# A change to a kernel

A Trainium2 kernel in raw Bass. Each change is traced through the code before it is run; then its result is given, and at the end why.

## The inputs

From the reference program:

~~~python
D_MODEL = 1024
BATCH = 1
SEQ = 256
DEPTH = 2
GRID_W = 64
CTX_LEN = 256
HEAD_DIM = 64
EPS = 1e-6
NEG = -1e30
FOURIER_WIDTH = D_MODEL // 2
FOURIER_GROUPS = 4
FOURIER_GROUP_CH = FOURIER_WIDTH // FOURIER_GROUPS
WIN_Q_HEADS = (D_MODEL // 2) // HEAD_DIM
WIN_KV_HEADS = 2
WIN_RADIUS = 128
WIN_BLOCK = 128
EV_IN_WIDTH = FOURIER_WIDTH + (WIN_Q_HEADS + 2 * WIN_KV_HEADS) * HEAD_DIM
EV_OUT_WIDTH = FOURIER_WIDTH + WIN_Q_HEADS * HEAD_DIM
NA_HEADS = D_MODEL // HEAD_DIM
NA_KH = 8
NA_KW = 16
ROPE_THETA = 10000.0
ROPE_FREQS = HEAD_DIM // 4
D_FF = ((8 * D_MODEL // 3 + 255) // 256) * 256
N_EVEN = (DEPTH + 1) // 2
N_ODD = DEPTH // 2
DEPTH_2 = 1
N_META = 16
D_HY = 512
HY_GROUPS = 8
HY_SHORT = 3
HY_EMB = 33
HY_BANDS = (HY_EMB - 1) // 2
HY_FFN = 64
HY_TARGET = 1e-2
HY_DECAY_HI = 0.3
HY_DECAY_LO = 1.5
D_RG = 1024
RG_HEADS = 8
RG_HEAD_DIM = D_RG // RG_HEADS
RG_CONV = 4
RG_C = 8.0
PEER_HEADS = 8
N_KEYS = 128
N_EXPERTS = N_KEYS * N_KEYS
D_KEY = 256
def setup_inputs(seed=0):
    out = dict(first_inputs(seed))
    for name, value in second_inputs(seed + 1).items():
        if name != "x":
            out[name + "_2"] = value
    return out
def setup_inputs(seed=0):
    import zlib
    import numpy as np
    out = dict(_drawn_inputs(seed))
    spreads = {}
    factors = {'norm1_g': 5.924,
     'norm2_g': 3.662,
     'ev_q_norm': 8.0,
     'ev_k_norm': 8.0,
     'ev_sink': 8.0,
     'od_q_norm': 8.0,
     'od_k_norm': 8.0,
     'od_rel_bias': 8.0,
     'g_final_2': 24.985,
     'b_gate_2': 54.832,
     'hy_freq_2': 37.477,
     'rg_gate_b_2': 200.0,
     'g_ffn_2': 200.0,
     'meta_2': 8.0,
     'g_mix_2': 8.0,
     'hy_conv_b_2': 8.0,
     'hy_w1_2': 2.699,
     'hy_b1_2': 2.699,
     'hy_w2_2': 2.814,
     'hy_b2_2': 3.702,
     'hy_w3_2': 2.704,
     'hy_b3_2': 3.581,
     'rg_conv_b_2': 64.0,
     'rg_gate_w_2': 18.192,
     'rg_lambda_2': 60.672}
    for name, (base, spread) in spreads.items():
        noise = np.random.default_rng([zlib.crc32(name.encode()), seed]).standard_normal(out[name].shape)
        drawn = base * np.exp(spread * noise) if base else spread * noise
        out[name] = __import__('jax').numpy.asarray(drawn.astype(out[name].dtype))
    for name, factor in factors.items():
        out[name] = (out[name] * factor).astype(out[name].dtype)
    return out
~~~

## The kernel

This version passes the check below. Parts that the changes do not touch are left out, as marked.

~~~python
from contextlib import ExitStack
import numpy as np
import concourse.bass as bass
from concourse import mybir
F32 = mybir.dt.float32
F32R = mybir.dt.float32r
U32 = mybir.dt.uint32
ALU = mybir.AluOpType
ACT = mybir.ActivationFunctionType
AX = mybir.AxisListType.X
P = 128
D = 1024
DC = D // P
L = 256
C = 256
T = L + C
QT = L // P
FF = 2816
FC = FF // P
HD = 64
# ... lines 21 to 34 left out
AHEAD = 37
EXTRA = 12
DONE = AHEAD + EXTRA
# ... lines 38 to 42 left out
PARTS = 3
# ... lines 44 to 62 left out
ORD = {}
# ... lines 64 to 67 left out
    ORD[_name] = _n[_k]
# ... lines 69 to 155 left out
Y0 = 0
# ... lines 157 to 186 left out
UNITS = 32
# ... lines 188 to 196 left out
def build(nc, t, out):
    with ExitStack() as ctx:
        small_zone = ctx.enter_context(nc.sbuf_tensor("small_zone", [P, NSMALL], F32))
        ring = ctx.enter_context(nc.sbuf_tensor("weight_ring", [P, RING * 1024], F32))
        with nc.sbuf_tensor("main_zone", [P, TAIL0], F32) as main_zone:
            with nc.sbuf_tensor("tail_zone", [P, SMALL0 - TAIL0], F32) as tail_zone:
                with nc.sbuf_tensor("second_rows", [P, 16 * P], F32) as second_rows:
                    pass
        ROUNDED = [(0, 6 * HY), (INV0, 2 * GROUPS * L + 3 * HY), (UT0, 6 * HY), (UTAB0, 5 * GW)]
        with ExitStack() as places:
            at, rounded_zones = 0, []
            for n, (lo, size) in enumerate(ROUNDED):
                if lo > at:
                    places.enter_context(nc.sbuf_tensor(f"between_rounded{n}", [P, lo - at], F32))
                rounded_zones.append((lo, size, places.enter_context(nc.sbuf_tensor(f"rounded{n}", [P, size], F32R))))
                at = lo + size
        with nc.sbuf_tensor("residual_place", [P, H0], F32):
            with nc.sbuf_tensor("act_parts", [P, 2 * DC * T], F32R) as act_parts:
                with nc.sbuf_tensor("ffn_hidden_parts", [P, 2 * FC * T], F32R) as ffn_hidden_parts:
                    with nc.sbuf_tensor("first_w_parts", [P, PARTS * 2 * 1024], F32R) as first_w_parts:
                        pass
                with nc.sbuf_tensor("even_rows_place", [P, OUTP0 - P0], F32):
                    with nc.sbuf_tensor("out_w_parts", [P, PARTS * 2 * 1024], F32R) as out_w_parts:
                        pass
        with nc.sbuf_tensor("attended_place", [P, P0], F32):
            with nc.sbuf_tensor("unused_query_columns", [P, DC * T], F32R) as unused_query_columns:
                pass
        with nc.sbuf_tensor("queries_place", [P, QPARTA0], F32):
            with nc.sbuf_tensor("query_w_parts0", [P, 2048], F32R) as query_w_parts0:
                with nc.sbuf_tensor("keys_ranks_place", [P, QPARTB0 - QPARTA0 - 2048], F32):
                    with nc.sbuf_tensor("query_w_parts1", [P, 2048], F32R) as query_w_parts1:
                        with nc.sbuf_tensor("expert_inputs_place", [P, QPARTD0 - QPARTB0 - 2048], F32):
                            with nc.sbuf_tensor("ahead_w_parts0", [P, 2048], F32R) as ahead_w_parts0:
                                pass
        with nc.sbuf_tensor("rows_ahead_place", [P, EARLY0], F32):
            with nc.sbuf_tensor("early_parts", [P, 2 * DC * L], F32R) as early_parts:
                pass
        with nc.sbuf_tensor("conv_rows_place", [P, YRP0], F32):
            with nc.sbuf_tensor("yr_parts", [P, 2 * RC * L], F32R) as yr_parts:
                with nc.sbuf_tensor("gate_rows_place", [P, MGP0 - YRP0 - 2 * RC * L], F32):
                    with nc.sbuf_tensor("merge_parts", [P, 2 * DC * L], F32R) as merge_parts:
                        pass
        with nc.sbuf_tensor("mixer_rows_place", [P, NP0], F32):
            with nc.sbuf_tensor("n0_parts", [P, 2 * DC * LT], F32R) as n0_parts:
                with nc.sbuf_tensor("mixer_gates_place", [P, PARTA0 - NP0 - 2 * DC * LT], F32):
                    with nc.sbuf_tensor("mix_w_parts0", [P, 2048], F32R) as mix_w_parts0:
                        with nc.sbuf_tensor("filter_place", [P, PARTB0 - PARTA0 - 2048], F32):
                            with nc.sbuf_tensor("mix_w_parts2", [P, 2048], F32R) as mix_w_parts2:
                                with nc.sbuf_tensor("residual_rows_place", [P, PARTC0 - PARTB0 - 2048], F32):
                                    with nc.sbuf_tensor("mix_w_parts1", [P, 2048], F32R) as mix_w_parts1:
                                        pass
        ctx.enter_context(nc.sbuf_tensor("gates_place", [P, TAIL0], F32))
        n2_parts = ctx.enter_context(nc.sbuf_tensor("n2_parts", [P, 2 * DC * L], F32R))
        w_parts = ctx.enter_context(nc.sbuf_tensor("w_parts", [P, PARTS * 2 * 1024], F32R))
# ... lines 251 to 257 left out
        mwp = [w[:, :].rearrange("p (h n) -> p h n", h=2) for w in (mix_w_parts2, mix_w_parts0, mix_w_parts1)]
        turn = ORD["wq"] % PARTS
        query_parts = {name: [[first, query_w_parts1, mix_w_parts1][(r - turn) % PARTS][:, :].rearrange("p (h n) -> p h n", h=2)
                              for r in range(PARTS)] for name, first in (("wq", query_w_parts0), ("peer0", ahead_w_parts0))}
        n0p = n0_parts[:, :].rearrange("p (h c n) -> p h c n", h=2, c=DC)
        yrp = yr_parts[:, :].rearrange("p (h c n) -> p h c n", h=2, c=RC)
# ... lines 264 to 270 stand in the diff
        def sem(name):
            return ctx.enter_context(nc.semaphore(name))
        def view(at, *dims, parts=P):
            n = int(np.prod(dims))
            if at >= SMALL0:
                v = small_zone[0:parts, at - SMALL0:at - SMALL0 + n]
            elif at >= TAIL0:
                assert at + n <= SMALL0
                v = tail_zone[0:parts, at - TAIL0:at - TAIL0 + n]
            else:
                assert at + n <= TAIL0
                v = main_zone[0:parts, at:at + n]
            if len(dims) == 2:
                return v.rearrange("p (a b) -> p a b", a=dims[0])
            if len(dims) == 3:
                return v.rearrange("p (a b c) -> p a b c", a=dims[0], b=dims[1])
            if len(dims) == 4:
                return v.rearrange("p (a b c d) -> p a b c d", a=dims[0], b=dims[1], c=dims[2])
            return v
# ... lines 290 to 417 left out
        gate_psum = sem("expert_gates_summed")
        gate_copied = sem("expert_gates_copied")
# ... lines 420 to 423 left out
        seeded = sem("residual_in_sum")
# ... lines 425 to 428 left out
        gate_kept = sem("later_gates_copied")
        parts_begun = sem("expert_blocks_begun")
        w_hi = sem("weight_high_parts")
        w_lo = sem("weight_low_parts")
# ... lines 433 to 436 left out
        half_sum = sem("expert_halves_added")
        gelu_ready = sem("expert_gelu_ready")
        ea_ready = sem("expert_activations_ready")
        ev_used = sem("expert_activations_used")
        acc_ready = sem("expert_sum_ready")
# ... lines 442 to 447 stand in the diff
        X = view(X0, DC, T)
        H = view(H0, DC, T)
        HR = view(HR0, DC, LT)
        N2 = view(N20, DC, L)
        raw = view(P0, DC, T)
# ... lines 453 to 463 left out
        GA = view(GA0, 2, 2, DC, 2)
# ... lines 465 to 489 left out
        mask_e = view(MASKE0, QT, T)
        bias = [[view(BIAS0 + (2 * qt + g) * 8 * L, 8, L) for g in range(2)] for qt in range(QT)]
        mask_o = view(MASKO0, QT, L)
        stat = view(ST0, 4, 2 * UNITS)
# ... lines 494 to 496 left out
        def keys_of(l, qt):
            return T if l == 1 or qt < QT else C
# ... lines 499 to 509 left out
        def _(sp):
            def load(s):
                sp.dma_start(slot(s), t["stream"][s, :, :]).then_inc(landed[PLACE[s]], 16)
            for s in range(RING):
                load(s)
            def release(s):
                last = LAST[s]
                split, n, name, i = KIND[last]
                if KIND[s][2] == "peer" and FIRST + EXTRA <= KIND[s][3] < FIRST + EXTRA + HALF:
                    return ea_ready, FIRST + (KIND[s][3] - FIRST - EXTRA + 1) * (1024 // L)
                if split:
                    return w_lo, n + 1
# ... lines 522 to 529 left out
            while s < NSLOTS:
# ... lines 531 to 535 left out
                if run < 2 * RING or LAST[s] != s - RING:
                    sp.wait_ge(sem_, v)
                    load(s)
                    s += 1
                    continue
                with sp.Fori(0, run // RING) as i:
                    for j in range(RING):
                        sp.wait_ge(sem_, i * RING + (v + j))
# ... lines 544 to 552 stand in the diff
            def weights(s, i=None):
                v = 16 * LOADS[s]
                pe.wait_ge(landed[PLACE[s]], v if i is None else i * 16 + v)
                return slot(s).rearrange("p (k m) -> p k m", k=8)
            def bank_of(n, i=None):
                if n >= LB:
# ... lines 559 to 703 left out
            def v_by_token(h):
# ... lines 705 to 709 left out
                for kb in range(4):
                    wb = split_block(ORD["od_in"] + 16 + 4 * h + kb).rearrange("p h (a k) m -> p h a (k m)", a=2)
                    for kk in range(2):
                        c = 2 * kb + kk
                        for tt, b in enumerate(VBANKS[h]):
                            for n, (hw, hx) in enumerate(TERMS):
                                mm = pe.matmul(bank[b][:, :], fin[:, hx, c, tt * P:(tt + 1) * P], wb[:, hw, kk, :],
                                               start=(c == 0 and n == 0), stop=(c == DC - 1 and n == 2))
                                if kk == 0 and tt == 0 and n == 0:
                                    mm.then_inc(parts_begun, 1)
# ... lines 720 to 972 left out
            def w_out2_first():
                wb = [split_block(ORD["w_out2"] + j, None, mwp) for j in range(2)]
                o = [bank_of(TILE["w_out2"] + j) for j in range(2)]
                for k in range(DC):
                    pe.wait_ge(mg_split, k + 1)
                    for j in range(2):
                        for n, (hw, hx) in enumerate(TERMS):
                            mm = pe.matmul(o[j][:, 0:L], wb[j][:, hw, k, :], mgp[:, hx, k, :],
                                           start=(k == 0 and n == 0), stop=(k == DC - 1 and n == 2))
                            if n == 0 and (j, k) in ((0, 0), (1, DC - 1)):
                                mm.then_inc(parts_begun, 1)
                        if k == DC - 1:
                            mm.then_inc(tile_ready, 1)
            def w_out2_tile(j):
                wb = split_block(ORD["w_out2"] + j, None, mwp)
                o = bank_of(TILE["w_out2"] + j)
                for k in range(DC):
                    for n, (hw, hx) in enumerate(TERMS):
                        mm = pe.matmul(o[:, 0:L], wb[:, hw, k, :], mgp[:, hx, k, :],
                                       start=(k == 0 and n == 0), stop=(k == DC - 1 and n == 2))
                        if k == 0 and n == 0:
                            mm.then_inc(parts_begun, 1)
# ... lines 995 to 1063 left out
            def query_first():
                wb = [split_block(ORD["wq"] + j, None, query_parts["wq"]) for j in range(2)]
                o = [bank_of(TILE["wq"] + j) for j in range(2)]
                for k in range(DC):
                    pe.wait_ge(early_split, k + 1)
                    for j in range(2):
                        for n, (hw, hx) in enumerate(TERMS):
                            mm = pe.matmul(o[j][:, 0:L], wb[j][:, hw, k, :], early[:, hx, k, :],
                                           start=(k == 0 and n == 0), stop=(k == DC - 1 and n == 2))
                            if n == 0 and (j, k) in ((0, 0), (1, DC - 1)):
                                mm.then_inc(parts_begun, 1)
# ... lines 1075 to 1082 left out
            def query_tile(name, j, rows=n2p, first=False):
                wb = split_block(ORD[name] + j, None, query_parts[name])
                o = bank_of(TILE[name] + j)
                for k in range(DC):
                    if first:
                        pe.wait_ge(normed, DC * 5 + k + 1)
                    for n, (hw, hx) in enumerate(TERMS):
                        mm = pe.matmul(o[:, 0:L], wb[:, hw, k, :], rows[:, hx, k, :],
                                       start=(k == 0 and n == 0), stop=(k == DC - 1 and n == 2))
                        if k == 0 and n == 0:
                            mm.then_inc(parts_begun, 1)
# ... lines 1094 to 1120 left out
            def gate_tokens(q):
# ... lines 1122 to 1124 left out
                if q >= 2:
                    pe.wait_ge(gate_copied, q - 1)
# ... lines 1127 to 1133 left out
                mm.then_inc(gate_psum, 1)
            pe.wait_ge(ks_copied, 8)
            acc = [bank[4 + n] for n in range(4)]
            def seed(n):
                for j in range(4):
                    c, tt = (n % 2) * 4 + j, n // 2
                    mm = pe.matmul(acc[n][:, j * P:(j + 1) * P], HR[:, c, META + tt * P:META + (tt + 1) * P], ident,
                                   start=(j == 0), stop=False, skip_group_check=True)
                mm.then_inc(seeded, 1)
# ... lines 1143 to 1155 left out
            pe.wait_ge(gate_copied, L // 8)
            B = ORD["peer"]
            def up(e, b, i=None):
                pe.wait_ge(w_lo, B + b + 1 if i is None else i * RING + (B + b + 1))
                w = wp[(B + b) % PARTS].rearrange("p h (k m) -> p h k m", k=DC)
                o = bank[e % 3]
                def high_product(k):
                    return pe.matmul(o[:, :], w[:, 0, k, :], n2p[:, :, k, :], start=(k == 0), stop=(k == DC - 1))
                def low_product(k):
                    return pe.matmul(o[:, 0:L], w[:, 1, k, :], n2p[:, 0, k, :], start=False, stop=False)
                high_product(0).then_inc(parts_begun, 1)
                low_product(0)
                for k in range(1, DC):
# ... lines 1169 to 1174 stand in the diff
                for n in range(4):
                    for m, (ha, hw) in enumerate(TERMS):
                        mm = pe.matmul(acc[n][:, :], ap_[:, e % 3, ha, (n // 2) * P:(n // 2 + 1) * P],
                                       wp[(B + b) % PARTS][:, hw, (n % 2) * 512:(n % 2 + 1) * 512], start=False,
                                       stop=(last and m == 2), skip_group_check=True)
                        if n == 0 and m == 0:
                            mm.then_inc(parts_begun, 1)
                    if last:
# ... lines 1183 to 1189 stand in the diff
            up(DONE + 1, DONE + 1)
            for e in range(DONE, DONE + 3):
                up(e + 2, up_block(e + 2))
                spread(e, spread_block(e))
            with pe.Fori(1, ROUNDS) as i:
                for e in range(DONE, DONE + 3):
                    up(e + 2, up_block(e + 2), i)
                    spread(e, spread_block(e), i)
            for e in range(DONE + 3 * ROUNDS, KEYS):
# ... lines 1199 to 1202 left out
        def _(act):
            links = [0]
            def link(ins):
                links[0] += 1
                ins.then_inc(act_chain, 1)
                act.wait_ge(act_chain, links[0])
            def square(k, c):
                if c == DC - 1:
                    act.activation(stat[:, 3, 0:1], ones[:, 0:1], ACT.Sqrt)
# ... lines 1212 to 1217 left out
            def ada_copy(phase):
                act.wait_ge(ada_rows, phase + 1)
                for half in range(2):
                    act.activation(ada_sums[phase][:, half, :], bank[ADA_BANKS[phase][half]][:, :],
                                   ACT.Copy).then_inc(ada_rows_copied, 1)
            def norm(k):
# ... lines 1224 to 1229 left out
                act.activation(rstd[:, 0:w], bank[6][:, 0:w], ACT.Sqrt, bias=small("eps"), scale=1.0 / D).then_inc(std_ready, 1)
                if k == 2:
                    high("od_in", PARTS - 1, begun=False)
                if k == 4:
                    high_mix(1)
                if k == 5:
                    act.wait_ge(rstd_spread, 6)
                    act.activation(rstd_rows, bank[5][:, 0:L], ACT.Copy).then_inc(rstd_kept, 1)
# ... lines 1238 to 1241 left out
                for c in range(DC):
                    act.wait_ge(scaled_ready, DC * k + c + 1)
                    if k >= 4:
                        act.activation([n0p, n2p][k - 4][:, 0, c, :], d["out"][:, c, :], ACT.Copy).then_inc(fin_hi, 1)
# ... lines 1246 to 1250 left out
                    for a, b, s in halves(d["n"]):
                        shift = MOD[:, d["layer"], 24 * d["which"] + c, s:s + 1]
                        if k == 0:
                            last = act.activation(fin[:, 0, c, a:b], raw[:, c, a:b], ACT.Identity, bias=shift,
                                                  scale=GA[:, 0, 0, c, s:s + 1])
# ... lines 1256 to 1261 left out
            def project_in(l, name, j, first):
# ... lines 1263 to 1271 left out
                act.activation(projections[l][:, j, 0:n], b[:, 0:n], ACT.Copy).then_inc(tile_free, 1)
                if j + PARTS < dict(STREAM)[name]:
                    high(name, j + PARTS)
            def qk_root(l, j):
# ... lines 1276 to 1280 left out
                act.activation(view(r_at, w), bank[4 + n % 2][:, 0:w], ACT.Sqrt, bias=small("eps"),
                               scale=1.0 / HD).then_inc(qk_std, 1)
            def v_copy():
                act.wait_ge(qk_ready, 1)
                act.wait_ge(vt_ready, 1)
                act.activation(V[0][:, :, 0, :], bank[2][:, :].rearrange("p (k n) -> p k n", k=4), ACT.Copy).then_inc(vt_copied, 1)
            def v_rows_out(h):
                for tt, b in enumerate(VBANKS[h]):
                    act.wait_ge(v_rows, 4 * h + tt + 1)
                    act.activation(V[1][:, tt, 4 * h:4 * h + 4, :], bank[b][:, :].rearrange("p (a n) -> p a n", a=4),
                                   ACT.Copy).then_inc(vt_copied, 1)
            def attention(l):
                u0 = l * PAIRS
                us = pairs(l)
                for i in range(PAIRS + 2):
# ... lines 1296 to 1301 left out
                    if i < PAIRS:
                        n = keys_of(l, us[i][1])
                        for half in range(2):
# ... lines 1305 to 1307 left out
                            act.activation(e, e, ACT.Exp, bias=stat[:, 1, u:u + 1], accum_out=stat[:, 2, u:u + 1]).then_inc(exp_ready, 1)
                    j = i - 2
                    if 0 <= j < PAIRS:
                        n = keys_of(l, us[j][1]) // P
                        for half in range(2):
# ... lines 1313 to 1315 left out
                            act.activation(att_pt[:, j % 2, half, 0:n], bank[2 + half][:, 0:n * P].rearrange("p (k n) -> p k n", k=n),
                                           ACT.Copy).then_inc(pt_copied, 1)
            def high(name, b, i=None, parts=None, begun=True):
                s, n = SLOT[name] + b, ORD[name] + b
                v = 16 * LOADS[s]
                act.wait_ge(landed[PLACE[s]], v if i is None else i * 16 + v)
                if n >= PARTS and begun:
                    act.wait_ge(parts_begun, n - PARTS + 2 if i is None else i * RING + (n - PARTS + 2))
                parts = fwp if parts is None else parts
                act.activation(parts[n % PARTS][:, 0, :], slot(s), ACT.Copy).then_inc(w_hi, 1)
            def high_out(b):
                s, n = SLOT["od_out"] + b, ORD["od_out"] + b
                act.wait_ge(landed[PLACE[s]], 16 * LOADS[s])
                if b >= PARTS:
                    act.wait_ge(parts_begun, n - PARTS + 2)
                act.activation(odp[n % PARTS][:, 0], slot(s).rearrange("p (k m) -> p k m", k=DC), ACT.Copy).then_inc(w_hi, 1)
# ... lines 1332 to 1378 left out
            sp = view(SP0, 6, 16)
            act.activation(sp[:, 1, :], sp[:, 0, :], ACT.Exp).then_inc(lam_exp, 1)
# ... lines 1381 to 1450 left out
            def decays(d, between):
# ... lines 1452 to 1454 left out
                act.activation(RG, RG, ACT.Exp, scale=-1.0).then_inc(decay_ready, 1)
# ... lines 1456 to 1463 left out
            def dft_copy(g):
                act.wait_ge(dft_ready, g + 1)
                act.activation(kspec[:, g, :], bank[4 + g % 2][:, :], ACT.Copy).then_inc(dft_copied, 1)
# ... lines 1467 to 1500 left out
            act.activation(yrp[:, 0], view(HFW0, RC, LT)[:, :, META:LT], ACT.Copy).then_inc(yr_hi, 1)
            split2(41, 44)
            middle_taps(range(4))
            def output_high(n):
                act.wait_ge(y_full, n + 1)
                act.activation(y_parts[INPUT_GROUPS[n]][0],
                               view([YT0, YT0 + HY, YT1, YT1 + HY, YT0 + 2 * HY][n], HY), ACT.Copy).then_inc(y_hi, 1)
            for m in range(DC):
                if m == 6:
                    for tt in range(3):
                        act.wait_ge(ut_ready, tt + 1)
                        rows = P if tt < 2 else 96
                        act.activation(u_hi[tt][0:rows], bank[[6, 7, 3][tt]][0:rows, :], ACT.Copy).then_inc(ut_hi, 1)
# ... lines 1514 to 1516 left out
                act.activation(MG[:, m, :], p[:, 0:L], ACT.Copy).then_inc(tile_free, 1)
# ... lines 1518 to 1521 left out
            for m in range(DC):
# ... lines 1523 to 1525 left out
                act.activation(mgp[:, 0, m, :], MG[:, m, :], ACT.Copy).then_inc(mg_hi, 1)
            for c in range(DC):
# ... lines 1528 to 1532 left out
                act.activation(early[:, 0, c, :], HR[:, c, META:LT], ACT.Identity, scale=par("gffn", c)).then_inc(early_hi, 1)
# ... lines 1534 to 1538 left out
            def key_scores(g):
                for tt in range(QT):
                    n = QT * g + tt
                    act.wait_ge(ks_ready, n + 1)
                    act.activation(s[:, tt, g, :], bank[4 + n % 2][:, :], ACT.Copy).then_inc(ks_copied, 1)
            for j in range(16):
                if j >= EARLY_QUERIES:
                    evacuated(act, "wq", EARLY_QUERIES)
                    b = tile("wq", j)
                    act.activation(q[:, j, :], b[:, 0:L], ACT.Copy).then_inc(tile_free, 1)
# ... lines 1549 to 1556 left out
            for e in range(AHEAD):
# ... lines 1558 to 1563 left out
                if e + PARTS < AHEAD:
                    high("peer0", e + PARTS, None, query_parts["peer0"])
            for n, at in enumerate((E1T0, E2T0, GT0)):
                act.wait_ge(picks_t, n + 1)
                act.activation(view(at, L), bank[n][:, 0:L], ACT.Copy).then_inc(picks_copied, 1)
            act.wait_ge(picks_copied, 3)
            for src, at in ((E1T0, NE1T0), (GT0, NGT0)):
                act.activation(view(at, L), view(src, L), ACT.Copy, scale=-1.0).then_inc(negated, 1)
# ... lines 1572 to 1575 left out
            def first_rows(q):
                if q >= 2:
                    act.wait_ge(gate_psum, q - 1)
# ... lines 1579 to 1584 left out
                for m in range(OWNP - OWN1):
                    j = 8 * q + OWN1 + m
                    last = act.activation(rows[:, m, :], rows[:, m, :], ACT.Relu, bias=gt[:, j:j + 1], scale=ngt[:, j:j + 1])
                last.then_inc(oh1_act, 1)
            def gates_out(q):
                act.wait_ge(gate_psum, q + 1)
                act.activation(later[:, 8 * q:8 * q + 8, :],
                               twins[q % 2][:, :].rearrange("p (t e) -> p t e", t=8)[:, :, AHEAD:], ACT.Copy).then_inc(gate_kept, 1)
# ... lines 1593 to 1595 left out
            act.wait_ge(w_lo, ORD["peer0"] + AHEAD)
            for q in range(L // 8 + 1):
                if q >= 2:
                    gates_out(q - 2)
# ... lines 1600 to 1604 left out
            def copy_half(e, i=None):
                n = e + 1 - DONE
                act.wait_ge(eu_ready, n if i is None else i * 3 + n)
                act.activation(view(HALF0 + e % 3 * L, L), bank[e % 3][:, L:2 * L], ACT.Copy).then_inc(half_copied, 1)
            def gelu(e, i=None):
                n = e + 1 - DONE
# ... lines 1611 to 1621 stand in the diff
            for e in range(DONE, DONE + 3):
                high("peer", up_block(e + 2), None, wp)
                copy_half(e + 1)
                high("peer", spread_block(e), None, wp)
                gelu(e + 1)
            with act.Fori(1, ROUNDS) as i:
                for e in range(DONE, DONE + 3):
                    high("peer", up_block(e + 2), i, wp)
                    copy_half(e + 1, i)
                    high("peer", spread_block(e), i, wp)
                    gelu(e + 1, i)
            for e in range(DONE + 3 * ROUNDS, KEYS):
                if e + 2 < KEYS:
                    high("peer", up_block(e + 2), None, wp)
                if e + 1 < KEYS:
                    copy_half(e + 1)
                high("peer", spread_block(e), None, wp)
                if e + 1 < KEYS:
                    gelu(e + 1)
            act.activation(stat[:, 3, 0:1], ones[:, 0:1], ACT.Sqrt)
            def final_root(tt):
                act.wait_ge(yvar_ready, tt + 1)
                act.activation(stat[:, 1, tt:tt + 1], stat[:, 1, tt:tt + 1], ACT.Sqrt, bias=small("eps"),
                               scale=1.0 / D).then_inc(ystd_ready, 1)
# ... lines 1646 to 1653 stand in the diff
            def link(ins):
                links[0] += 1
                ins.then_inc(dve_chain, 1)
                dve.wait_ge(dve_chain, links[0])
            def ts(o, a, s1, s2, op0, op1=None):
                if op1 is None:
                    return dve.tensor_scalar(o, a, s1, None, op0)
                return dve.tensor_scalar(o, a, s1, s2, op0, op1)
            def stt(o, a, s, b, op0, op1):
                return dve.scalar_tensor_tensor(out=o, in0=a, scalar=s, in1=b, op0=op0, op1=op1)
            def tt_(o, a, b, op):
                return dve.tensor_tensor(o, a, b, op)
            def first_mods(h):
# ... lines 1667 to 1670 left out
                link(ts(GA[:, 0, 0, c], MOD[:, 0, 8 + 4 * h:12 + 4 * h, :], 1.0, None, ALU.add))
                g = view(PAR0 + PAR["n1g"], DC, 1)[:, c].broadcast_to([P, 4, 2])
                tt_(GA[:, 0, 0, c], GA[:, 0, 0, c], g, ALU.mult).then_inc(mods_ready, 1)
            def first_norm():
                w = T // 4
                dve.wait_ge(std_ready, 1)
                dve.reciprocal(rstd[:, 0:w], rstd[:, 0:w]).then_inc(rstd_ready, 1)
# ... lines 1678 to 1681 left out
                low("ev_in", 0)
# ... lines 1683 to 1689 left out
                for c in range(DC):
                    dve.wait_ge(mods_ready, c // 4 + 1)
                    for a, b, s in halves(T):
                        last = ts(full[:, c, a:b], raw[:, c, a:b], GA[:, 0, 0, c, s:s + 1], MOD[:, 0, c, s:s + 1], ALU.mult, ALU.add)
# ... lines 1694 to 1696 left out
                    if c == 4:
                        low("ev_in", 1)
# ... lines 1699 to 1709 left out
            def norm(k):
# ... lines 1711 to 1714 left out
                dve.reciprocal(rstd[:, 0:w], rstd[:, 0:w]).then_inc(rstd_ready, 1)
# ... lines 1716 to 1778 left out
            def attention(l):
                u0 = l * PAIRS
                us = pairs(l)
                if l == 1:
                    evacuated(dve, "od_in", 16)
                    dve.wait_ge(w_lo, ORD["od_in"] + 24)
                for i in range(PAIRS + 3):
                    if i < PAIRS:
# ... lines 1787 to 1790 left out
                        for half in range(2):
# ... lines 1792 to 1808 left out
                            dve.tensor_reduce(stat[:, 1, u:u + 1], s[:, 0:n + (l == 0)], AX, ALU.max, negate=True).then_inc(rowmax_ready, 1)
                    j = i - 1
                    if 0 <= j < PAIRS:
                        for half in range(2):
                            u = 2 * (u0 + j) + half
                            dve.wait_ge(exp_ready, u + 1)
                            dve.reciprocal(stat[:, 3, u:u + 1], stat[:, 2, u:u + 1]).then_inc(rsum_ready, 1)
# ... lines 1816 to 1842 left out
            def low(name, b, i=None, parts=None):
                s, n = SLOT[name] + b, ORD[name] + b
                dve.wait_ge(w_hi, n + 1 if i is None else i * RING + (n + 1))
                parts = fwp if parts is None else parts
                tt_(parts[n % PARTS][:, 1, :], slot(s), parts[n % PARTS][:, 0, :].bitcast(F32),
                    ALU.subtract).then_inc(w_lo, 1)
# ... lines 1849 to 1887 left out
            def softplus():
                sp = view(SP0, 6, 16)
# ... lines 1890 to 1927 left out
            sp = view(SP0, 6, 16)
# ... lines 1929 to 2152 left out
            def last_norm():
                dve.wait_ge(std_ready, 6)
                dve.reciprocal(rstd[:, 0:L // 4], rstd[:, 0:L // 4]).then_inc(rstd_ready, 1)
# ... lines 2156 to 2159 left out
                for c in range(DC):
# ... lines 2161 to 2164 left out
                    stt(N2[:, c, :], HR[:, c, META:LT], par("gffn", c), rstd_rows, ALU.mult, ALU.mult).then_inc(scaled_ready, 1)
# ... lines 2166 to 2212 left out
            for g in range(PH // 2):
                dve.wait_ge(ks_copied, QT * (g + 1))
# ... lines 2215 to 2260 left out
            def gate_ahead(h, i=None):
                if i is None and h == 1:
                    dve.wait_ge(gate_psum, L // 8)
# ... lines 2264 to 2267 left out
                tt_(a, twins[h][:, :].rearrange("p (t e) -> p t e", t=8)[:, :, 0:AHEAD], a, ALU.mult).then_inc(gate_copied, 1)
            def rows(i=None):
                def col(v, j, n=1):
                    return v[:, j:j + n] if i is None else v[:, bass.ds(i * 16 + j, n)]
                for g in range(2):
                    if i is not None:
                        dve.wait_ge(gate_psum, i * 2 + (g - 1))
                    tt_(one2[:, 8 * g:8 * g + 8, :], col(e2, 8 * g, 8).unsqueeze(2).broadcast_to([P, 8, P]),
                        keys.unsqueeze(1).broadcast_to([P, 8, P]), ALU.is_equal).then_inc(oh2, 1)
                    for j in range(8 * g, 8 * g + OWN1):
                        ts(one1[:, j, :], keys, col(e1, j), col(gt, j), ALU.is_equal, ALU.mult).then_inc(oh1, 1)
# ... lines 2279 to 2285 left out
            dve.wait_ge(gate_copied, L // 8)
            s0 = SLOT["peer"]
            def gated(e):
                x = e - FIRST
                if 0 <= x < EXTRA:
                    a = kept[x]
                    dve.wait_ge(extra_gated, x + 1)
                else:
                    a = gates[:, e if x < 0 else e - EXTRA, :]
                if e >= 3:
                    dve.wait_ge(ev_used, e - 2)
                dve.tensor_copy(ap_[:, e % 3, 0, :], a).then_inc(a_hi, 1)
                dve.wait_ge(a_hi, e + 1)
                tt_(ap_[:, e % 3, 1, :], a, ap_[:, e % 3, 0, :].bitcast(F32), ALU.subtract).then_inc(ea_ready, 1)
            def add_halves(e, i=None):
                n = e + 1 - DONE
# ... lines 2302 to 2304 left out
            def activate(e, i=None):
                p = bank[e % 3][:, 0:L]
                n = e + 1 - DONE
# ... lines 2308 to 2310 left out
                tt_(p.unsqueeze(2), p.unsqueeze(2), g, ALU.mult).then_inc(a_full, 1)
                dve.wait_ge(a_full, n if i is None else i * 3 + n)
                if i is not None:
                    dve.wait_ge(ev_used, i * 3 + (e - 2))
                elif e >= 3:
                    dve.wait_ge(ev_used, e - 2)
# ... lines 2317 to 2323 stand in the diff
            for b in range(DONE, DONE + 2):
                low("peer", b, None, wp)
            add_halves(DONE)
            activate(DONE)
            for e in range(DONE, DONE + 3):
                low("peer", up_block(e + 2), None, wp)
                add_halves(e + 1)
                low("peer", spread_block(e), None, wp)
                activate(e + 1)
            with dve.Fori(1, ROUNDS) as i:
                for e in range(DONE, DONE + 3):
                    low("peer", up_block(e + 2), i, wp)
                    add_halves(e + 1, i)
                    low("peer", spread_block(e), i, wp)
                    activate(e + 1, i)
            for e in range(DONE + 3 * ROUNDS, KEYS):
                if e + 2 < KEYS:
                    low("peer", up_block(e + 2), None, wp)
                if e + 1 < KEYS:
                    add_halves(e + 1)
                low("peer", spread_block(e), None, wp)
                if e + 1 < KEYS:
                    activate(e + 1)
            dve.wait_ge(gfinal_in, 16)
            y, gf = view(Y0, QT, 2, 512), view(GF0, 2, 512)
            def final_mean(tt):
# ... lines 2350 to 2365 stand in the diff
            pool.dma_start(view(PAR0, NPAR), t["params"][:, :]).then_inc(params_in, 16)
            pool.dma_start(X[:, :, 0:L], t["xT"].rearrange("(c p) n -> p c n", p=P)).then_inc(x_in, 16)
            pool.dma_start(X[:, :, L:T], t["ctxT"].rearrange("(c p) n -> p c n", p=P)).then_inc(x_in, 16)
            pool.wait_ge(ada_rows, 1)
            pool.dma_start(view(DFTE0, 1280), t["dft_even"][:, :]).then_inc(even_in, 16)
            pool.dma_start(view(MASKE0, QT * T), t["mask_even"][:, :]).then_inc(even_in, 16)
# ... lines 2372 to 2378 left out
            def attention(l):
                for i, (pair, qt) in enumerate(pairs(l)):
# ... lines 2381 to 2387 left out
                    for half in range(2):
# ... lines 2389 to 2391 left out
                        pool.tensor_scalar(e, e, stat[:, 3, u:u + 1], 1.0, ALU.mult, ALU.mult).then_inc(probs_ready, 1)
# ... lines 2393 to 2395 left out
            pool.dma_start(view(MASKO0, QT * L), t["mask_odd"][:, :]).then_inc(bias_in, 16)
            for qt in range(QT):
# ... lines 2398 to 2403 left out
            for qt in range(QT):
# ... lines 2405 to 2424 left out
            def low(name, b):
                s, n = SLOT[name] + b, ORD[name] + b
                pool.wait_ge(w_hi, n + 1)
                w = query_parts[name][n % PARTS]
                pool.tensor_tensor(w[:, 1, :], slot(s), w[:, 0, :].bitcast(F32), ALU.subtract).then_inc(w_lo, 1)
            pool.wait_ge(w_lo, ORD["wq"])
# ... lines 2431 to 2437 left out
            def stage(slot, j, i=None):
# ... lines 2439 to 2455 left out
            with pool.Fori(1, L // 16) as i:
                for g in range(2):
                    pool.wait_ge(gate_psum, i * 2 + (g - 1))
# ... lines 2459 to 2465 left out
            for x in range(EXTRA):
                if x:
                    pool.wait_ge(ev_used, x)
                a = kept[x].unsqueeze(2)
                pool.tensor_tensor(a, a, later[:, :, x:x + 1], ALU.mult).then_inc(extra_gated, 1)
            pool.wait_ge(ea_ready, KEYS)
            pool.dma_start(view(GF0, D), t["g_final"].rearrange("(a n) -> a n", a=1).broadcast_to([P, D])).then_inc(gfinal_in, 16)
def tables():
# ... lines 2474 to 2499 left out
    scale = 1 / np.sqrt(P * L)
# ... lines 2501 to 2528 left out
    tt = np.linspace(0, 1, LT, dtype=f)
# ... lines 2530 to 2627 left out
~~~

## The check

Each version is built for the chip and then run in the instruction-level simulator with its race detector on. The run must end, and the outputs must be finite and agree with the reference within bounds. A version can fail by a data race, a semaphore race, a deadlock, NaN or inf, wrong values, a read of memory that it has not written, or a refusal by the build. The simulator fills memory that was never written with NaN and refuses most reads of bytes that still belong to an earlier tile. The race detector takes semaphore waits and drains, with what follows from them, as order. Queue order serves between TensorE's matmuls and transposes, except in the row-tile case below; on another engine it does not order a compute instruction's write after an earlier compute instruction's read, whatever the distance. It also counts as data races, when nothing orders them, two engines on one PSUM bank and 32-partition quadrant, reads included; two matmuls from different row tiles of one tiling mode into one bank and quadrant; and two Pool instructions in which different Q7 cores both read or both write the same 16 partitions, the cores being counted from each operand's start partition. A wait on an engine's compute instruction covers its earlier compute instructions. Most reads of SBUF or PSUM bytes last written under another tensor's name are refused, padding included.

## Change 1, to the kernel above

~~~diff
--- before.py
+++ after.py
@@ -264,7 +264,8 @@
         mgp = merge_parts[:, :].rearrange("p (h c n) -> p h c n", h=2, c=DC)
         early = early_parts[:, :].rearrange("p (h c n) -> p h c n", h=2, c=DC)
         n2p = n2_parts[:, :].rearrange("p (h c n) -> p h c n", h=2, c=DC)
-        wp = [w_parts[:, r * 2048:(r + 1) * 2048].rearrange("p (h n) -> p h n", h=2) for r in range(PARTS)]
+        wp = [w_parts[:, r * 2048:(r + 1) * 2048].rearrange("p (h n) -> p h n", h=2)
+              for r in [(n - ORD["peer"]) % PARTS for n in range(PARTS)]]
         ap_ = a_parts[:, :].rearrange("p (r h n) -> p r h n", r=3, h=2)
         twins = [ctx.enter_context(nc.psum_tensor(f"banks{2 * i}", [P, 1024], F32)) for i in range(4)]
         bank = [twins[i // 2][:, i % 2 * 512:(i % 2 + 1) * 512] for i in range(8)]
@@ -442,6 +443,9 @@
         ysq_ready = sem("final_squares_ready")
         yvar_ready = sem("final_var_ready")
         ystd_ready = sem("final_std_ready")
+        y_gained = sem("final_rows_times_gain")
+        yscale_ready = sem("final_factor_ready")
+        scaled_out = sem("third_quarter_of_rows_scaled")
         out_ready = sem("out_ready")
         out_done = sem("out_done")
         FOUR = view(FOUR0, 4, T)
@@ -544,9 +548,11 @@
                         src = t["stream"][bass.ds(i * RING + (s + j), 1), :, :].rearrange("a p n -> p (a n)")
                         sp.dma_start(slot(s + j), src).then_inc(landed[PLACE[s + j]], 16)
                 s += run // RING * RING
-            for tt in range(QT):
-                sp.wait_ge(out_ready, tt + 1)
-                sp.dma_start(out[0, tt * P:(tt + 1) * P, :], view(Y0 + tt * D, D)).then_inc(out_done, 16)
+            sp.wait_ge(out_ready, 2)
+            sp.wait_ge(scaled_out, 1)
+            sp.dma_start(out[0, P:2 * P, :], view(Y0 + D, D)).then_inc(out_done, 16)
+            sp.wait_ge(out_ready, 3)
+            sp.dma_start(out[0, 0:P, :], view(Y0, D)).then_inc(out_done, 16)
             sp.wait_ge(out_done, 16 * QT)
         @block.tensor
         def _(pe):
@@ -1169,6 +1175,20 @@
                     low_product(k)
                     mm = high_product(k)
                 mm.then_inc(eu_ready, 1)
+            def first_spread():
+                pe.wait_ge(ea_ready, 1)
+                pe.wait_ge(w_hi, B + 1)
+                for stage in (((0, 0), (1, 0)), ((0, 1),)):
+                    if stage == ((0, 1),):
+                        pe.wait_ge(w_lo, B + 1)
+                    for n in range(4):
+                        for ha, hw in stage:
+                            mm = pe.matmul(acc[n][:, :], ap_[:, 0, ha, (n // 2) * P:(n // 2 + 1) * P],
+                                           wp[B % PARTS][:, hw, (n % 2) * 512:(n % 2 + 1) * 512], start=False,
+                                           stop=False, skip_group_check=True)
+                            if n == 0 and (ha, hw) == (0, 0):
+                                mm.then_inc(parts_begun, 1)
+                mm.then_inc(ev_used, 1)
             def spread(e, b, i=None, last=False):
                 pe.wait_ge(ea_ready, e + 1 if i is None else i * 3 + (e + 1))
                 pe.wait_ge(w_lo, B + b + 1 if i is None else i * RING + (B + b + 1))
@@ -1183,7 +1203,8 @@
                         mm.then_inc(acc_ready, 1)
                 if not last:
                     mm.then_inc(ev_used, 1)
-            for e in range(DONE):
+            first_spread()
+            for e in range(1, DONE):
                 spread(e, e)
             pe.wait_ge(gate_kept, L // 8)
             up(DONE, DONE)
@@ -1611,11 +1632,14 @@
                 act.wait_ge(half_sum, n if i is None else i * 3 + n)
                 b = bank[e % 3][:, 0:L]
                 act.activation(b, b, ACT.Gelu_apprx_tanh).then_inc(gelu_ready, 1)
-            act.wait_ge(seeded, 4)
+            act.wait_ge(gate_psum, L // 8 - 1)
             high("peer", 0, None, wp)
+            act.wait_ge(gate_psum, L // 8)
+            high("peer", 1, None, wp)
             act.wait_ge(gate_copied, L // 8)
             gates_out(L // 8 - 1)
-            for b in range(1, DONE + 2):
+            act.wait_ge(seeded, 4)
+            for b in range(2, DONE + 2):
                 high("peer", b, None, wp)
             copy_half(DONE)
             gelu(DONE)
@@ -1646,8 +1670,13 @@
             for n in range(4):
                 act.wait_ge(acc_ready, n + 1)
                 act.activation(view(FS0 + 512 * n, 512), bank[4 + n][:, :], ACT.Square, accum_out=stat[:, 0, n:n + 1]).then_inc(ysq_ready, 1)
-                if n >= 2:
-                    final_root(n - 2)
+                if n == 2:
+                    final_root(0)
+            final_root(1)
+            act.wait_ge(yscale_ready, 2)
+            act.wait_ge(y_gained, 3)
+            y = view(Y0, QT, 2, 512)
+            act.activation(y[:, 1, 0, :], y[:, 1, 0, :], ACT.Copy, scale=stat[:, 1, 1:2]).then_inc(scaled_out, 1)
         @block.vector
         def _(dve):
             links = [0]
@@ -2317,7 +2346,10 @@
                 dve.tensor_copy(ap_[:, e % 3, 0, :], p).then_inc(a_hi, 1)
                 dve.wait_ge(a_hi, e + 1 if i is None else i * 3 + (e + 1))
                 tt_(ap_[:, e % 3, 1, :], p, ap_[:, e % 3, 0, :].bitcast(F32), ALU.subtract).then_inc(ea_ready, 1)
-            for e in range(DONE):
+            gated(0)
+            low("peer", 0, None, wp)
+            dve.wait_ge(seeded, 4)
+            for e in range(1, DONE):
                 low("peer", e, None, wp)
                 gated(e)
             dve.wait_ge(gate_kept, L // 8)
@@ -2350,16 +2382,29 @@
                 dve.wait_ge(ysq_ready, 2 * tt + 2)
                 v = stat[:, 1, tt:tt + 1]
                 tt_(v, stat[:, 0, 2 * tt:2 * tt + 1], stat[:, 0, 2 * tt + 1:2 * tt + 2], ALU.add).then_inc(yvar_ready, 1)
-            def final_rows(tt):
+            def final_gain(n):
+                dve.wait_ge(ysq_ready, n + 1)
+                tt_(y[:, n // 2, n % 2, :], bank[4 + n][:, :], gf[:, n % 2, :], ALU.mult).then_inc(y_gained, 1)
+            def final_scale(tt):
                 dve.wait_ge(ystd_ready, tt + 1)
                 v = stat[:, 1, tt:tt + 1]
-                link(dve.reciprocal(v, v))
-                for n in range(2):
-                    last = stt(y[:, tt, n, :], bank[4 + 2 * tt + n][:, :], v, gf[:, n, :], ALU.mult, ALU.mult)
-                last.then_inc(out_ready, 1)
-            for tt in range(QT):
-                final_mean(tt)
-                final_rows(tt)
+                dve.reciprocal(v, v).then_inc(yscale_ready, 1)
+                dve.wait_ge(yscale_ready, tt + 1)
+            def final_half(n):
+                dve.wait_ge(y_gained, n + 1)
+                v = stat[:, 1, n // 2:n // 2 + 1]
+                ts(y[:, n // 2, n % 2, :], y[:, n // 2, n % 2, :], v, None, ALU.mult).then_inc(out_ready, 1)
+            for n in range(2):
+                final_gain(n)
+            final_mean(0)
+            final_scale(0)
+            final_gain(2)
+            final_half(0)
+            final_mean(1)
+            final_gain(3)
+            final_scale(1)
+            final_half(3)
+            final_half(1)
         @block.gpsimd
         def _(pool):
             pool.dma_start(view(SMALL0, NSM), t["smalls"][:, :]).then_inc(params_in, 16)
~~~

### Trace

1. The hunks in the diff's order.
- `wp`: the three 2048-column regions of `w_parts` are permuted.
- New semaphores `y_gained`, `yscale_ready`, `scaled_out`.
- SP tail: rows P:2P go out first, on `out_ready` 2 and `scaled_out` 1, then rows 0:P on `out_ready` 3.
- PE: `first_spread()` replaces `spread(0, 0)`; banks 4 to 7, `ap_` slot 0, block 0; `parts_begun`, `ev_used`.
- ACT: blocks 0 and 1 get their high parts before `seeded` 4.
- ACT tail: `final_root(1)` after the loop, then one in-place scaling of `y[:, 1, 0, :]`.
- DVE: `gated(0)` and `low("peer", 0)` come first, then a wait on `seeded`.
- DVE tail: gain first, factor afterwards; three quarters scaled on DVE.

2. `wp`. The index is still `(B + b) % PARTS`, and entry n is region `(n - ORD["peer"]) % 3`, so block b lies in region b % 3. All printed users (`up`, `spread`, `first_spread`, `high` and `low` with `parts=wp`) go through this one list, so writer and reader agree. Reuse distance stays three blocks: `high` of block 3 waits for `parts_begun` at B+2, the count from `spread(1)`'s first matmul, which follows every `first_spread` matmul on PE. Region 0 is then free.

3. `first_spread` counts. `parts_begun` is incremented only at n = 0 with (0,0), so once, as `spread` does. `ev_used` is incremented once, on the last matmul of the second stage (n = 3, (0,1)). The pairs are (0,0), (1,0), (0,1): high×high, low×high, high×low, the three terms of a split product. `start=False` adds to the seed, and every seed matmul precedes on the same queue. The first stage reads both halves of `ap_` slot 0, covered by `ea_ready` 1, whose increment sits on the low half's write; the high half was waited for through `a_hi`. It reads only `hw = 0`, covered by `w_hi` B+1. The second stage waits for `w_lo` B+1. Operands have the shapes of `spread`.

4. Can w_lo B+1 be met by another increment, since Pool also increments `w_lo`? ACT has `act.wait_ge(w_lo, ORD["peer0"] + AHEAD)` before the gate loop, and peer0 runs AHEAD blocks before peer. `high("peer", 0)` comes after it, and DVE's low 0 waits for `w_hi` B+1. The Pool increments are therefore ordered before it.

5. Is there a cycle? ACT high 0 needs `gate_psum` 31, already implied by `gates_out(30)` at q = 32 of the loop. Its `parts_begun` target is B-1, block 1's is B, both reached by peer0 blocks alone. High 1 needs `gate_psum` 32; PE's gate q = 31 needs `gate_copied` 30, which DVE supplies without ACT's later work. ACT then waits `gate_copied` 32 before `gates_out(31)`, so DVE and ACT do not read that bank together. High 2 needs `parts_begun` B+1, from `first_spread`; that needs `ea_ready` 1 from `gated(0)`, which needs nothing of high 2. DVE's `seeded` 4 comes from PE matmuls issued before the printed `pe.wait_ge(gate_copied, L // 8)`; the calls of `seed` are left out, but nothing printed makes them depend on expert blocks. No cycle is found.

6. Does an early write hit bytes still in use? High 0 now writes region 0's high half with gates 0 to 30 finished, where before it waited for all four seeds. Low 0 and `gated(0)` on DVE follow `dve.wait_ge(gate_psum, L // 8)` in `gate_ahead` and `gate_copied` 32, so all one-hot readers are behind them. High 1 waits `gate_psum` 32. What remains is region 0's high half against the q = 31 one-hot rows, and regions 0, block 1's high half and `ap_` slot 0 against the seed's operands `HR` and `ident`. The offsets of these views and of `a_parts` are left out. The waits fit a layout in which one-hot rows alternate by parity (DVE writes `one2[:, 8 * g:8 * g + 8, :]`, g = q mod 2) and the residual reaches only later bytes: low 1, `gated(1)` and high 2 do stay behind `seeded`. No printed line shows an overlap, so the question stays open.

7. DVE after the new wait: for e = 1, `low` waits `w_hi` B+2, `gated(1)` writes slot 1. At e = 3, `ev_used` 1 is `first_spread`'s, which frees slot 0. In `gated(0)` the wait `a_hi` 1 is its own first increment. The counts for e = 1 to 48 do not change.

8. Tail, banks. ACT squares bank 4+n after `acc_ready` n+1; DVE's `final_gain(n)` reads the same bank after `ysq_ready` n+1, so the ACT read has ended, and PE is finished with that bank. While DVE reads bank 4, ACT reads bank 5: different banks, no collision as the Trainium skill's PSUM page defines it. `final_gain` has one PSUM input and one SBUF input, which that page allows. `gf` is guarded by `gfinal_in` 16.

9. Tail, values. DVE runs gain 0, gain 1, mean 0 (`ysq_ready` 2, `yvar_ready` 1), factor 0, gain 2, half 0, mean 1 (`yvar_ready` 2), gain 3, factor 1, half 3, half 1. ACT runs square 0, 1, 2, root 0 (`yvar_ready` 1), square 3, root 1 (`yvar_ready` 2). Root 0 needs only mean 0, which needs squares 0 and 1; mean 1 needs square 3, which ACT issues after root 0. No cycle. `final_scale` waits for its own `yscale_ready`, so the reciprocal is not read stale, the same-engine hazard that the Trainium skill's VectorE page warns of. Each `final_half(n)` waits `y_gained` n+1, and gains increment in order 0 to 3.

10. Fourth quarter of work: `y[:, 1, 0, :]` is gain 2, covered by `y_gained` 3; the factor `stat[:, 1, 1:2]` is covered by `yscale_ready` 2. No DVE `final_half(2)` exists, so it is scaled once. The scale operand is [P,1]; the ScalarE page gives scale as an immediate or a per-partition pointer. Printed code pairs pointers with `Identity` and `Copy` with an immediate; the page states no exclusion for a plain copy, though the builder's own rule is not visible.

11. Output. `out_ready` 1 is half 0, 2 is half 3, 3 is half 1. Rows P:2P need quarters 2 and 3: `scaled_out` 1 and `out_ready` 2. Rows 0:P need 0 and 1: `out_ready` 3. `out_done` 32 is the full sum of two DMAs, so sharing one semaphore is harmless.

12. Does `y[0, 0]` land too early, after `ysq_ready` 1 instead of 2? The last `spread` matmuls of n = 1 and square 1 lie in between on the other engines. PE reads `ap_` and `w_parts`, outside main-zone columns 0 to 2047. Square 1 writes `FS0 + 512`; FS0's value is left out, but if it equals Y0 each quarter n meets only square n, already awaited, and if disjoint nothing meets. ACT's new local `y` shadows nothing printed.

13. Weighing: counts, order, operands and arithmetic close. The riskiest new access is the early write of region 0 and `ap_` slot 0 before `seeded`; `gate_psum` 31 and 32 cover the one-hot readers if the halves lie by parity, and the staged `seeded` waits fit the rest. A data race there is the main remaining way to fail, with refusal of the pointer scale a distant second. The forecast is a pass.

Verdict before the run: it passes the check (chance of passing: 75 in 100).

### Result

The version passed the check. It also gave the right result on a Trainium2 chip.

## Why change 1 passed

A near version failed with a data race:

~~~text
PsumBankConflict: PSUM bank conflict (core 0): Activation READ(banks2) and the earlier DVE READ(banks2) both use PSUM bank 2, partitions 0-31, and nothing orders them: the earlier instruction is DVE instruction #1718 and engine Activation is only synchronized with DVE instructions through #1716.
Prior Instruction I-16051 : DVE TensorTensor wait:S[expert_gates_summed]>=32 out=[dt.float32@main_zone_set+248:[[32768, 128], [1, 8], [256, 37]]] in=[dt.float32@banks2_set:[[1024, 128], [128, 8], [1, 37]], dt.float32@main_zone_set+248:[[32768, 128], [1, 8], [256, 37]]] op=AluOpType.mult  update:S[expert_gates_copied]++1
[cut]
~~~

From that version to this one (the hunks that bear on the fault; 5 others are left out):

~~~diff
--- before.py
+++ after.py
@@ -1632,6 +1635,8 @@
             act.wait_ge(gate_psum, L // 8 - 1)
             high("peer", 0, None, wp)
+            act.wait_ge(gate_psum, L // 8)
+            high("peer", 1, None, wp)
+            act.wait_ge(gate_copied, L // 8)
             gates_out(L // 8 - 1)
-            high("peer", 1, None, wp)
             act.wait_ge(seeded, 4)
             for b in range(2, DONE + 2):
~~~

The tightest place is the handover of the gate banks at the start of the expert phase. In `gate_ahead`, DVE reads `twins[h]` after `dve.wait_ge(gate_psum, L // 8)` and increments `gate_copied`; in `gates_out`, ACT reads `twins[q % 2]` after `act.wait_ge(gate_psum, q + 1)`. For q = 31 both waits ask for 32, so PE's last gate product releases both engines onto the same bank, and two reads there count as a conflict. `act.wait_ge(gate_copied, L // 8)` before `gates_out(L // 8 - 1)` puts DVE's read first.

The near version had `gates_out(L // 8 - 1)` directly after `high("peer", 0, None, wp)`, without that wait. Its message names this pair: the DVE TensorTensor with `S[expert_gates_summed]>=32` that updates `S[expert_gates_copied]`, reading `banks2`, against an Activation read of `banks2`, with Activation synchronized only through DVE #1716 while the read is #1718. The rule is in the message and in the skill's PSUM page: two engines on one bank and quadrant collide, reads included.

In the tail, `dve.wait_ge(ysq_ready, n + 1)` does the same for ACT's square and DVE's gain on bank 4+n. No message printed shows a conflict there.

The trace in hindsight. The forecast was right. Step 5 decided the gate bank: DVE and ACT "do not read that bank together" because of the wait on `gate_copied` 32. Step 8 closed the same risk on banks 4 to 7.

Step 2 is right where it says block 3 waits for "the count from `spread(1)`'s first matmul". With n = B+3, `parts_begun` must reach n - 3 + 2 = B+2. Block 2's target is B+1, given by `first_spread` (step 5), so B+2 does come from block 1. The number stands, so the step is sound.



Steps 5 and 6 rested on left-out lines (the calls of `seed`, the offsets), step 10 on an unseen builder rule, and step 12 on the value of FS0. The pass settles these for the checker, and the right chip result supports it.

To carry over. When work on ACT or DVE is moved earlier around a PSUM bank that both read, check that one engine waits on the other's completion count; a shared wait on the TensorE producer releases both at once.
